# A change to a kernel

A Trainium2 kernel in raw Bass. Each change is traced through the code before it is run; then its result is given, and at the end why.

## The inputs

From the reference program:

~~~python
D_MODEL = 2048
BATCH = 1
SEQ = 256
DEPTH = 2
CHUNK = 64
N_MIXERS = 2
N_A = (DEPTH + N_MIXERS - 1) // N_MIXERS
N_B = DEPTH // N_MIXERS
NORM_EPS = 1e-6
SGU_BLOCK = 128
SGU_WIDTH = 2 * D_MODEL
SGU_GROUPS = 16
SGU_GROUP_DIM = SGU_WIDTH // SGU_GROUPS
MLA_HEADS = 16
Q_LORA_RANK = 448
KV_LORA_RANK = 512
QK_NOPE_DIM = 128
QK_ROPE_DIM = 64
V_HEAD_DIM = 128
MLA_WIDTH = MLA_HEADS * V_HEAD_DIM
ROPE_THETA = 10000.0
Q_BLOCK = 128
DEPTH_2 = 1
HG_HEADS = 8
HG_KDIM = 128
HG_VDIM = 128
HG_QF = HG_HEADS * HG_KDIM
HG_WIDTH = HG_HEADS * HG_VDIM
HG_CHUNK = 64
AT_HEADS = 16
AT_KV_HEADS = 2
AT_HEAD_DIM = 64
AT_GROUP = AT_HEADS // AT_KV_HEADS
AT_WIDTH = AT_HEADS * AT_HEAD_DIM
AT_KV_WIDTH = AT_KV_HEADS * AT_HEAD_DIM
WINDOW = 128
BLOCK = 128
D_FF = 4 * D_MODEL
EPS = 1e-6
SPLIT_SIZES = (HG_QF, HG_QF, HG_WIDTH, HG_WIDTH, AT_WIDTH, AT_KV_WIDTH, AT_KV_WIDTH, D_MODEL, D_MODEL)
D_IN = sum(SPLIT_SIZES)
_drawn_inputs = setup_inputs
def setup_inputs(seed=0):
    out = dict(first_inputs(seed))
    for name, value in second_inputs(seed + 1).items():
        if name != "x":
            out[name + "_2"] = value
    return out
def setup_inputs(seed=0):
    import zlib
    import numpy as np
    out = dict(_drawn_inputs(seed))
    spreads = {}
    factors = {'ada_b': 2.765,
     'sgu_norm_g': 5.411,
     'sgu_b_s': 4.506,
     'mla_q_norm_g': 7.779,
     'mla_kv_norm_g': 3.465,
     'q_norm_2': 3.831,
     'k_norm_2': 5.216,
     'sinks_2': 27.317}
    for name, (base, spread) in spreads.items():
        noise = np.random.default_rng([zlib.crc32(name.encode()), seed]).standard_normal(out[name].shape)
        drawn = base * np.exp(spread * noise) if base else spread * noise
        out[name] = __import__('jax').numpy.asarray(drawn.astype(out[name].dtype))
    for name, factor in factors.items():
        out[name] = (out[name] * factor).astype(out[name].dtype)
    return out
~~~

## The kernel

This version passes the check below. Parts that the changes do not touch are left out, as marked.

~~~python
from contextlib import ExitStack, contextmanager
import concourse.bass as bass
import numpy as np
from concourse import mybir
ALU = mybir.AluOpType
ACT = mybir.ActivationFunctionType
F32 = mybir.dt.float32
F32R = mybir.dt.float32r
BF16 = mybir.dt.bfloat16
U32 = mybir.dt.uint32
AX = mybir.AxisListType.X
P = 128
T = 2
S = 256
D = 2048
KT = D // P
W2 = 4096
NB = 512
EPS = 1e-6
RAWS = 4
CHUNKS = 4
CW = 1024
AHEAD = 3
LAND = 64
# ... lines 25 to 49 left out
class Count:
    def __init__(self, base=0):
        self.base, self.each, self.turn = base, 0, None
    def at(self, more=0):
        v = self.base + more
        return v if self.turn is None else self.turn * self.each + v
class Counts:
    def __init__(self):
        self.by = {k: Count() for k in ("raw", "chunk", "acc", "stg", "tg", "ada", "nrm", "dv", "ac", "po", "head", "swa", "hg", "sq", "kept")}
        self.raw, self.chunk, self.acc, self.stg, self.tg, self.ada, self.nrm, self.dv, self.ac, self.po, self.head, self.swa, self.hg, self.sq, self.kept = self.by.values()
@contextmanager
def turns(eng, n, n_turns, **each):
# ... lines 62 to 66 left out
    wrong = {k: c.base - start[k] for k, c in n.by.items() if c.base - start[k] != c.each and not (k == "raw" and c.base == start[k])}
    assert not wrong, wrong
    for k, c in n.by.items():
        c.turn, c.base = None, start[k] + n_turns * c.each
# ... lines 71 to 79 left out
def build(nc, d, out):
    ctx = ExitStack()
    with ctx:
        def sb(name, shape, dt=F32):
            return ctx.enter_context(nc.sbuf_tensor(name, shape, dt))
        def sem(name):
            return ctx.enter_context(nc.semaphore(name))
        x = sb("x", [P, T, D])
        a_hi, a_lo = sb("a_hi", [P, KT, S], F32R), sb("a_lo", [P, KT, S], F32R)
        v = sb("v", [P, T, W2])
        y = sb("y", [P, T, D])
        raw = sb("raw", [P, RAWS, 2 * CW])
# ... lines 92 to 94 left out
        acc = sb("acc", [P, NB])
# ... lines 96 to 98 left out
        cond = sb("cond", [P, KT])
        hscale = sb("hscale", [P, KT])
        gpost = sb("gpost", [P, KT])
        ones = sb("ones", [P, 1])
# ... lines 103 to 105 left out
        with nc.sbuf_tensor("ws", [P, 16, P], F32) as ws, nc.sbuf_tensor("wt", [P, 16, P], F32) as wt, \
                nc.sbuf_tensor("gain", [P, W2], F32) as gain:
# ... lines 108 to 112 left out
            kt_all = ov("kt_all", [P, 2, S])
            v_at = ov("v_at", [P, T, P])
            rows = ov("rows", [P, 272])
            qt_cur = ov("qt_cur", [P, S])
            swa_s = ov("swa_s", [P, 384])
            swa_pt = ov("swa_pt", [P, 384])
            h_qf = ov("h_qf", [P, 2, T, P])
            h_k, h_g, h_v, h_gate = (ov(k, [P, T, P]) for k in ("h_k", "h_g", "h_v", "h_gate"))
            h_junk = over.enter_context(nc.sbuf_tensor("h_junk", [P, T, P], BF16))
            h_cum = ov("h_cum", [P, S])
            h_e = ov("h_e", [P, 4, S])
            h_a, h_kt = ov("h_a", [P, T, P]), ov("h_kt", [P, T, P])
            h_s = ov("h_s", [P, 3, P])
            nrm = ov("nrm", [P, 3, T, 18])
            w_nm, w_sum, w_es, w_rec = (ov(k, [P, T]) for k in ("w_nm", "w_sum", "w_es", "w_rec"))
            h_n = ov("h_n", [P, 3, T])
        b_hi, b_lo = sb("b_hi", [P, KT, S], F32R), sb("b_lo", [P, KT, S], F32R)
# ... lines 130 to 135 stand in the diff
        tick = sb("tick", [P, RAWS + 1])
        m_qn, m_kn, m_kr, m_qr, m_t = (y[:, 0, k * S:(k + 1) * S] for k in range(5))
        m_v = y[:, 0, 5 * S:6 * S].rearrange("p (t c) -> p t c", t=T)
        m_s, m_pt = y[:, 1, 0:384], y[:, 1, 384:768]
        m_max, m_sum, m_rec = y[:, 1, 768:770], y[:, 1, 770:772], y[:, 1, 772:774]
        m_t2 = y[:, 1, 1024:1024 + S]
        ident = cst[:, C_ID:C_ID + P]
        tri = cst[:, C_TRI:C_TRI + P]
        ps = ctx.enter_context(nc.psum_tensor("ps", [P, 8, NB], F32))
        landed = [sem(f"raw_landed{k}") for k in range(RAWS)]
        raw_free, hi_ready, lo_ready, chunk_used = (sem(k) for k in ("raw_free", "hi_ready", "lo_ready", "chunk_used"))
        acc_free, stage_free = sem("acc_free"), sem("stage_free")
        small_landed, x_landed, gain_landed, rows_landed = (sem(k) for k in ("small_landed", "x_landed", "gain_landed", "rows_landed"))
        set_up = sem("set_up")
        vec_turned, vec_kept, cond_ready = sem("vec_turned"), sem("vec_kept"), sem("cond_ready")
        ada_acc, ada_summed, ada_kept = sem("ada_acc"), sem("ada_summed"), sem("ada_kept")
        t_turned, t_kept, t_hi, t_lo = (sem(k) for k in ("t_turned", "t_kept", "t_hi", "t_lo"))
        n_ss, n_var, n_sd, n_rstd, n_out = (sem(k) for k in ("n_ss", "n_var", "n_sd", "n_rstd", "n_out"))
        v_ready, ln_done, sp_turned, sp_kept, sp_mixed, vm_act, vm_vec = (sem(k) for k in ("v_ready", "ln_done", "sp_turned", "sp_kept", "sp_mixed", "vm_act", "vm_vec"))
        gain_cols, gate_rows, x_updated = sem("gain_cols"), sem("gate_rows"), sem("x_updated")
        dv_step, ac_step, po_step = sem("dv_step"), sem("ac_step"), sem("po_step")
        c_ready, kr_ready, kr_kept = sem("c_ready"), sem("kr_ready"), sem("kr_kept")
        m_proj, m_evac, m_roped, m_scored, m_maxed, m_exped, m_turned, m_ptk, m_pv, m_rcp, m_out = (
            sem(k) for k in ("m_proj", "m_evac", "m_roped", "m_scored", "m_maxed", "m_exped", "m_turned", "m_ptk", "m_pv", "m_rcp", "m_out"))
        y_ready = sem("y_ready")
        q_cur, w_scored, w_maxed, w_exped, w_turned, w_ptk, w_pv, w_rcp, w_out = (
            sem(k) for k in ("q_cur", "w_scored", "w_maxed", "w_exped", "w_turned", "w_ptk", "w_pv", "w_rcp", "w_out"))
        h_in, h_fg, h_log, h_turned, h_cumk, h_diff, h_exp, h_prod, h_amm, h_am, h_ktk, h_upd, h_st, h_om, h_sq, h_v1, h_sd1, h_done = (
            sem(f"h_{k}") for k in ("in", "fg", "log", "turned", "cumk", "diff", "exp", "prod", "amm", "am", "ktk", "upd", "st", "om", "sq", "v1", "sd1", "done"))
# ... lines 165 to 170 stand in the diff
        block = ctx.enter_context(nc.Block())
        def kslab(w, r, col, width=NB, kts=4):
            return w.rearrange("(k p) n -> p k n", p=P)[:, kts * r:kts * (r + 1), bass.ds(col, width)]
        def load(sp, n, *parts):
            k = n.raw.base % RAWS
            sp.wait_ge(raw_free, n.raw.at(1))
            for place, source, adds in parts:
                sp.dma_start(place(raw[:, k, :]), source).then_inc(landed[k], adds)
            n.raw.base += 1
        def whole(kts=4, width=NB):
            return lambda s: s[:, 0:kts * width].rearrange("p (k n) -> p k n", k=kts)
        def sp_block(sp, n, w, col, k0=0, slabs=4, ada=None, half=0):
            for g in range(slabs):
                load(sp, n, (whole(), kslab(w, k0 + g, col), LAND))
                if ada is not None and g % 2:
                    load(sp, n, (whole(), kslab(ada[0], 2 * half + g // 2, ada[1]), LAND))
        def sp_pairs(sp, n, w, col, n_turns, k0=0, slabs=4, ada=None):
            per = 8 * slabs // 4 + (4 if ada is not None else 0)
            with turns(sp, n, n_turns, raw=per) as i:
                for b in range(2):
                    a = None if ada is None else (ada[0], i * NB + ada[1])
                    sp_block(sp, n, w, i * (2 * NB) + (col + b * NB), k0, slabs, a, b)
        @block.sync
        def _(sp):
            n = Counts()
            sp.wait_ge(set_up, 2)
            sp.dma_start(cst[:, :], d["constants"]).then_inc(small_landed, 16)
            ra, rb = tf[:, 0, 0:P], tf[:, 0, P:2 * P]
            small = [
                (ra[A_C:A_C + 16], d["c"].rearrange("a (r q) -> (a r) q", q=P)),
                (ra[A_PRE:A_PRE + 32], d["pre_g"].rearrange("a (r q) -> (a r) q", q=P)),
                (ra[A_POST:A_POST + 32], d["post_g"].rearrange("a (r q) -> (a r) q", q=P)),
                (ra[A_MIX:A_MIX + 16], d["norm_mix_2"].rearrange("a (r q) -> (a r) q", q=P)),
                (ra[A_FFN:A_FFN + 16], d["norm_ffn_2"].rearrange("a (r q) -> (a r) q", q=P)),
                (ra[A_KVG:A_KVG + 4], d["mla_kv_norm_g"].rearrange("a (r q) -> (a r) q", q=P)),
                (rb[B_ADA:B_ADA + 96], d["ada_b"].rearrange("a (r q) -> (a r) q", q=P)),
                (rb[B_BS:B_BS + 16], d["sgu_b_s"].rearrange("a g t -> (a g) t")),
                (rb[B_QG:B_QG + 4, 0:112], d["mla_q_norm_g"].rearrange("a (r q) -> (a r) q", q=112)),
            ]
            for place, source in small:
                sp.dma_start(place, source).then_inc(small_landed, 16)
# ... lines 212 to 222 stand in the diff
                b = 3 + 2 * j
                sp_pairs(sp, n, m, col, 2, k0=k0, ada=(ada1, b * NB) if b < 11 else (ada0, 2 * D + (b - 11) * NB))
            w = d["mla_w_in"][0]
            for g in range(8):
                if g < 4:
                    load(sp, n, (lambda s: whole()(s)[:, :, 0:448], kslab(w, g, 0, 448), LAND))
                else:
                    load(sp, n, (whole(), kslab(w, g - 4, 448), LAND))
                if g % 2:
                    load(sp, n, (whole(), kslab(ada1, g // 2, 11 * NB), LAND))
            wk = w.rearrange("(k p) n -> p k n", p=P)
            load(sp, n, (lambda s: whole(16, P)(s)[:, :, 0:64], wk[:, :, 960:1024], 16),
                 (lambda s: whole(16, P)(s)[:, :, 64:96], wk[:, :, 992:1024], 16),
                 (lambda s: whole(16, P)(s)[:, :, 96:128], wk[:, :, 960:992], 32))
            uq = d["mla_w_uq"][0].rearrange("(k p) n -> p k n", p=112)
            ukv = d["mla_w_ukv"][0].rearrange("(k p) n -> p k n", p=P)
            with turns(sp, n, 4, raw=8) as i:
                for j in range(4):
                    q0 = i * (4 * 192) + j * 192
                    load(sp, n,
                         (lambda s: whole()(s)[0:112, :, 0:192], uq[:, :, bass.ds(q0, 192)], 16),
                         (lambda s: whole()(s)[0:112, :, 192:224], uq[:, :, bass.ds(q0 + 160, 32)], 16),
                         (lambda s: whole()(s)[0:112, :, 224:256], uq[:, :, bass.ds(q0 + 128, 32)], 16),
                         (lambda s: whole()(s)[:, :, 256:512], ukv[:, :, bass.ds(i * 1024 + j * 256, 256)], 16))
                    load(sp, n, (whole(), kslab(w, j, i * NB + 1024), LAND))
            sp_pairs(sp, n, d["mla_w_out"][0], 0, 2)
            w = d["w_in_2"][0]
            for g in range(2):
                load(sp, n, (whole(8, 256), kslab(w, g, 5120, 256, 8), LAND))
            for b in range(2):
                sp_block(sp, n, w, 4096 + b * NB)
            wg = w.rearrange("(k p) n -> p k n", p=P)
            for half in range(2):
                with turns(sp, n, 4, raw=8) as i:
                    for g in range(4):
                        c0 = i * P + half * 512
                        load(sp, n, *((lambda s, q=q: whole()(s)[:, :, q * P:(q + 1) * P],
                                       wg[:, 4 * g:4 * g + 4, bass.ds(c0 + q * 1024, P)], 16) for q in range(4)))
                    sp_block(sp, n, w, i * NB + (5376 + half * D))
            for m in ("w_hg_out_2", "w_at_out_2"):
                for b in range(4):
                    sp_block(sp, n, d[m][0], b * NB, slabs=2)
            sp_pairs(sp, n, d["w_out_2"][0], 0, 2)
            for c in range(5):
                if c < 4:
                    sp_pairs(sp, n, d["w_up_2"][0], c * D, 2)
                if c:
                    sp_pairs(sp, n, d["w_down_2"][0], 0, 2, k0=4 * (c - 1))
            o = out.rearrange("b (t p) n -> p (b t) n", p=P)
            for b in range(4):
                sp.wait_ge(stage_free, 2 + STAGED - 8 + 2 * (b + 1))
                sp.dma_start(o[:, :, b * NB:(b + 1) * NB], x[:, :, b * NB:(b + 1) * NB]).then_inc(stored, 16)
            sp.wait_ge(stored, 64)
        def hi_next(act, n, ahead=AHEAD):
            q = n.chunk.base + ahead
            r = raw_of(q)
            here = LAND * (r // RAWS + 1)
            if n.raw.turn is not None:
                here = n.raw.turn * (LAND // RAWS * n.raw.each) + here
            act.wait_ge(landed[r % RAWS], here)
            act.wait_ge(chunk_used, n.chunk.at(ahead + 1))
            nc.scalar.activation(hi[:, q % CHUNKS, :], raw[:, r % RAWS, q % 2 * CW:(q % 2 + 1) * CW],
                                 ACT.Copy).then_inc(hi_ready, 1)
# ... lines 286 to 290 left out
        def act_result(act, n, dst, func=ACT.Copy, aset=None, width=NB):
            act.wait_ge(chunk_used, n.chunk.at(CHUNKS))
            for t in range(T):
                s = n.acc.base // 2 % 2 if aset is None else aset
                if dst is None:
                    act.wait_ge(stage_free, n.stg.at(t + 1))
                to = stage[:, t, :] if dst is None else dst(t)
                nc.scalar.activation(to, ps[:, 2 * s + t, 0:width], func).then_inc(acc_free, 1)
            n.acc.base += 2
            if dst is None:
                n.stg.base += 2
        def mla_out(act, n, i, j):
            act.wait_ge(m_pv, n.head.at(1))
            act.wait_ge(m_rcp, n.head.at())
            for t in range(T):
                nc.scalar.activation(v[:, t, bass.ds(i * NB + (D + j * P), P)], ps[:, 6 + t, 384:512], ACT.Copy,
                                     scale=m_rec[:, t:t + 1]).then_inc(m_out, 1)
        def act_pairs(act, n, n_turns, dst, func=ACT.Copy, raws=8, last=False):
            add = dict(raw=raws, chunk=16, acc=4, stg=0 if dst else 4)
            with turns(act, n, n_turns, **add) as i:
# ... lines 311 to 334 left out
        def act_split(act, n, groups, dst, w=P, scale=None, modulated=False, fresh=False):
            for g in range(groups):
# ... lines 337 to 344 left out
                    act.wait_ge(chunk_used, n.chunk.base + CHUNKS)
                if scale is None:
                    ins = nc.scalar.activation(dst[0:w, 2 * g:2 * g + 2, :], source.rearrange("p (k s) -> p k s", k=2), ACT.Copy)
                else:
                    for e in range(2):
                        ins = nc.scalar.activation(dst[0:w, 2 * g + e, :], source[:, e * S:(e + 1) * S], ACT.Copy, scale=scale(2 * g + e))
                ins.then_inc(t_hi, 1)
                n.tg.base += 1
        @block.scalar
        def _(act):
            n = Counts()
            for t in range(T):
                act.dma_start(x[:, t, :], d["x"][0, t * P:(t + 1) * P, :]).then_inc(x_landed, 16)
            act.dma_start(ws[:, :, :], d["sgu_w_s"][0].rearrange("g t s -> t g s")).then_inc(ws_landed, 16)
            act.wait_ge(vec_kept, 1)
            nc.scalar.activation(cond[:, :], va[:, A_C:A_C + KT], ACT.Silu).then_inc(cond_ready, 1)
            act.wait_ge(x_landed, 32)
# ... lines 362 to 367 stand in the diff
                    n.chunk.base += 1
            for k in range(AHEAD):
                hi_next(act, n, k)
            act.dma_start(gain[:, :], d["sgu_norm_g"][0].partition_broadcast(P)).then_inc(gain_landed, 16)
            for b in range(2):
                act_result(act, n, lambda t: v[:, t, b * NB:(b + 1) * NB], ACT.Gelu)
            act_pairs(act, n, 3, lambda i, b, t: v[:, t, bass.ds(i * (2 * NB) + (b + 2) * NB, NB)], ACT.Gelu, raws=12)
            act_root(act, n)
            act_pairs(act, n, 2, lambda i, b, t: y[:, t, bass.ds(i * (2 * NB) + b * NB, NB)], ACT.Gelu, raws=12)
            for g in range(8):
                act.wait_ge(sp_mixed, 2 * g + 1)
                for e in range(2):
                    gg = 2 * g + e
                    ins = nc.scalar.activation(v[:, 0, gg * S:(gg + 1) * S], ps[:, 4 + g % 2, e * S:(e + 1) * S],
                                               ACT.Identity, bias=vb[:, B_BS + gg:B_BS + gg + 1])
                ins.then_inc(vm_act, 1)
            act_pairs(act, n, 2, None, ACT.Silu, raws=12)
            act_blocks_turning(act, n, b_hi, ACT.Gelu)
            act_pairs(act, n, 2, None, ACT.Silu, raws=12)
            act_blocks_turning(act, n, a_hi, ACT.Copy, lambda b, t: y[:, t, b * NB:(b + 1) * NB])
# ... lines 388 to 405 left out
            act_split(act, n, 2, b_hi, 112, scale=lambda k: vb[0:112, B_QG + k:B_QG + k + 1])
            act_split(act, n, 2, b_hi[:, 4:8, :], scale=lambda k: va[:, A_KVG + k:A_KVG + k + 1])
            with turns(act, n, 4, raw=8, chunk=16, acc=2, head=4) as i:
                for j in range(4):
                    act_steps(act, n, 1)
                    act.wait_ge(chunk_used, n.chunk.at(CHUNKS + 1))
                    nc.scalar.activation(m_qn, ps[:, 4, 0:S], ACT.Copy).then_inc(m_evac, 1)
                    nc.scalar.activation(m_kn, ps[:, 5, 0:S], ACT.Copy).then_inc(m_evac, 1)
                    act_steps(act, n, 1)
                    act.wait_ge(m_pv, n.head.at(1))
                    nc.scalar.activation(m_v, ps[:, 5, S:2 * S].rearrange("p (t c) -> p t c", t=T), ACT.Copy).then_inc(m_evac, 1)
# ... lines 417 to 436 left out
            act_split(act, n, 8, a_hi, scale=lambda k: va[:, A_MIX + k:A_MIX + k + 1])
# ... lines 438 to 457 left out
            for half in range(2):
                with turns(act, n, 4, raw=8, chunk=16, acc=4, swa=2, hg=1) as i:
                    for e in range(2):
# ... lines 461 to 471 left out
                        for t in range(T):
                            nc.scalar.activation(y[:, t, bass.ds(i * P + (1024 + half * 512 + e * 64), 64)],
                                                 ps[:, 6, t * 64:(t + 1) * 64], ACT.Copy, scale=w_rec[:, t:t + 1]).then_inc(w_out, 1)
# ... lines 475 to 482 left out
                    nc.scalar.activation(h_v[:, :, :], part(2), ACT.Copy).then_inc(acc_free, 2)
# ... lines 484 to 488 left out
                    nc.scalar.activation(h_cum[:, :], ps[:, 5, 0:S], ACT.Copy).then_inc(h_cumk, 1)
                    act.wait_ge(h_diff, n.hg.at(1))
                    nc.scalar.activation(h_e[:, 0, :], h_d[:, 0, :], ACT.Exp).then_inc(h_exp, 1)
                    nc.scalar.activation(h_e[:, 1, :], h_d[:, 0, :], ACT.Exp, scale=-1.0).then_inc(h_exp, 1)
                    nc.scalar.activation(h_e[:, 2, :], h_cum[:, :], ACT.Exp).then_inc(h_exp, 1)
                    nc.scalar.activation(h_e[:, 3, :], h_d[:, 1, :], ACT.Exp, scale=-1.0).then_inc(h_exp, 1)
                    act_steps(act, n, 3)
                    act.wait_ge(h_amm, n.hg.at(1))
                    nc.scalar.activation(h_kt[:, :, :], ps[:, 7, 0:S].rearrange("p (t c) -> p t c", t=T), ACT.Copy).then_inc(h_ktk, 1)
# ... lines 498 to 517 left out
            act_split(act, n, 8, a_hi, scale=lambda k: va[:, A_FFN + k:A_FFN + k + 1])
# ... lines 519 to 523 left out
            act_blocks_turning(act, n, a_hi, ACT.Copy)
            for b in range(4):
                act_steps(act, n, 8, last=(b == 3))
                act_result(act, n, None)
            assert n.stg.base == STAGED
        def lo_next(dve, n, ahead=AHEAD):
            q = n.chunk.base + ahead
            r = raw_of(q)
            dve.wait_ge(hi_ready, n.chunk.at(ahead + 1))
            nc.vector.tensor_tensor(lo[:, q % CHUNKS, :], raw[:, r % RAWS, q % 2 * CW:(q % 2 + 1) * CW],
                                    hi[:, q % CHUNKS, :].bitcast(F32), ALU.subtract).then_inc(lo_ready, 1)
            if q % 2:
                raw_done(dve, n)
        def raw_done(dve, n):
            k = n.raw.base % RAWS
            nc.vector.memset(tick[:, k:k + 1], 0.0).then_inc(raw_free, 1)
            n.raw.base += 1
        def then(dve, n, ins):
# ... lines 542 to 560 stand in the diff
            raw_done(dve, n)
        def ada_keep(dve, n, layer, col):
            dve.wait_ge(ada_summed, n.ada.at(1))
            nc.vector.tensor_copy(mod[:, layer, bass.ds(col, 4)], ps[:, 7, 0:4]).then_inc(ada_kept, 1)
            n.ada.base += 1
        def dve_steps(dve, n, k, last=False, ada=False):
            for s in range(k):
                if not last or s < k - AHEAD:
                    lo_next(dve, n)
                if ada and n.chunk.base % 4 == 0:
                    ada_sum(dve, n, n.chunk.base // 4 % 4)
                n.chunk.base += 1
        def dve_norm(dve, n, width):
            n.sq.base += 2
            dve.wait_ge(n_ss, n.sq.base)
            nc.vector.tensor_scalar(var[:, :], ss[:, :], 1.0 / width, EPS, ALU.mult, ALU.add).then_inc(n_var, 1)
            dve.wait_ge(n_sd, n.nrm.base + 1)
# ... lines 578 to 580 left out
        def dve_split(dve, n, groups, hi_to, lo_to, w=P, scale=None):
            for g in range(groups):
# ... lines 583 to 585 left out
                if scale is None:
                    ins = nc.vector.tensor_tensor(lo_to[0:w, k:k + 2, :], bank.rearrange("p (k s) -> p k s", k=2),
                                                  hi_to[0:w, k:k + 2, :].bitcast(F32), ALU.subtract)
                else:
                    for e in range(2):
                        ins = nc.vector.scalar_tensor_tensor(out=lo_to[0:w, k + e, :], in0=bank[:, e * S:(e + 1) * S], scalar=scale(k + e),
# ... lines 592 to 594 left out
        def dve_split_modulated(dve, n, groups, hi_to, lo_to, scale, shift):
# ... lines 596 to 601 left out
            for g in range(first, first + groups):
# ... lines 603 to 605 left out
                for e in range(2):
                    k = 2 * (g - first) + e
                    ins = nc.vector.tensor_scalar(tf[:, g % 2, e * S:(e + 1) * S], ps[:, 4 + g % 2, e * S:(e + 1) * S],
                                                  scale(k), shift(k), ALU.mult, ALU.add)
# ... lines 610 to 615 left out
        def dve_pairs(dve, n, n_turns, raws=8, stats=None, ada=None):
            add = dict(raw=raws, chunk=16, acc=4, ada=1 if ada else 0, dv=15 if ada else 0)
            with turns(dve, n, n_turns, **add) as i:
                for b in range(2):
                    dve_steps(dve, n, 8, ada=ada is not None)
# ... lines 621 to 629 left out
        def dve_blocks_turning(dve, n, hi_to, lo_to, ada=None):
            for b in range(4):
                for e in range(2):
                    dve_steps(dve, n, 3, ada=ada is not None)
                    g = 2 * b + e
                    dve_split(dve, n, 1, hi_to[:, 2 * g:2 * g + 2, :], lo_to[:, 2 * g:2 * g + 2, :])
                dve_steps(dve, n, 2, ada=ada is not None)
# ... lines 637 to 639 left out
        def layer_in(dve, n, layer):
            then(dve, n, nc.vector.scalar_tensor_tensor(
                out=hscale[:, :], in0=mod[:, layer, 16:32], scalar=1.0, in1=va[:, A_PRE + 16 * layer:A_PRE + 16 * layer + 16],
                op0=ALU.add, op1=ALU.mult))
            dve_split_modulated(dve, n, 8, a_hi, a_lo, scale=lambda k: hscale[:, k:k + 1], shift=lambda k: mod[:, layer, k:k + 1])
        def layer_out(dve, n, layer):
            dve_norm(dve, n, D)
            dve.wait_ge(gate_rows, layer + 1)
            for t in range(T):
                then(dve, n, nc.vector.scalar_tensor_tensor(out=y[:, t, :], in0=y[:, t, :], scalar=rstd[:, t:t + 1],
                     in1=ps[:, 4:8, :].rearrange("p a b -> p (a b)"), op0=ALU.mult, op1=ALU.mult))
            for t in range(T):
                ins = nc.vector.tensor_tensor(x[:, t, :], x[:, t, :], y[:, t, :], ALU.add)
            ins.then_inc(x_updated, 1)
        def gate_cols(dve, n, layer):
            nc.vector.tensor_tensor(gpost[:, :], mod[:, layer, 32:48], va[:, A_POST + 16 * layer:A_POST + 16 * layer + 16],
                                    ALU.mult).then_inc(gain_cols, 1)
        @block.vector
        def _(dve):
            n = Counts()
            dve.wait_ge(vec_turned, 1)
            nc.vector.tensor_copy(va[:, :], ps[:, 4, 0:A_ROWS]).then_inc(vec_kept, 1)
            nc.vector.tensor_copy(vb[:, :], ps[:, 4, P:P + B_ROWS]).then_inc(vec_kept, 1)
            norm_x(dve, n)
# ... lines 664 to 674 stand in the diff
                nc.vector.tensor_tensor(mod[:, 0, k4], mod[:, 0, k4], vb[:, B_ADA + 4 * i:B_ADA + 4 * i + 4], ALU.add)
                then(dve, n, nc.vector.tensor_tensor(mod[:, 0, c4], mod[:, 0, c4], vb[:, B_ADA + 16 + 4 * i:B_ADA + 20 + 4 * i], ALU.add))
                then(dve, n, nc.vector.scalar_tensor_tensor(out=hscale[:, k4], in0=mod[:, 0, c4], scalar=1.0,
                     in1=va[:, A_PRE + 4 * i:A_PRE + 4 * i + 4], op0=ALU.add, op1=ALU.mult))
                dve_split_modulated(dve, n, 2, a_hi[:, k4, :], a_lo[:, k4, :], scale=lambda k: hscale[:, 4 * i + k:4 * i + k + 1],
                                    shift=lambda k: mod[:, 0, 4 * i + k:4 * i + k + 1])
                for k in range(4):
                    lo_next(dve, n, 0)
                    n.chunk.base += 1
            for k in range(AHEAD):
                lo_next(dve, n, k)
            def stats(block):
                dve.wait_ge(acc_free, n.acc.at(4))
                for t in range(T):
                    nc.vector.bn_stats(cnt[:, t, bass.ds(block, 1), :], v[:, t, bass.ds(block * NB, NB)])\
                        .then_inc(v_ready, 1)
            for g in range(4):
# ... lines 692 to 703 left out
            nc.vector.tensor_scalar(var[:, :], agg[:, :].rearrange("p (t k) -> p t k", k=2)[:, :, 1], 1.0, EPS, ALU.mult, ALU.add).then_inc(n_var, 1)
# ... lines 705 to 708 left out
            with turns(dve, n, 2, raw=12, chunk=16, acc=4, ada=1, dv=15) as i:
                for b in range(2):
                    for q in range(4):
                        dve_steps(dve, n, 2, ada=True)
                        piece = vflat[:, bass.ds(i * W2 + (4 * b + q) * NB, NB)]
# ... lines 714 to 717 left out
            for g in range(8):
                dve.wait_ge(sp_mixed, 2 * g + 2)
                for e in range(2):
                    gg = 2 * g + e
                    ins = nc.vector.tensor_scalar(v[:, 1, gg * S:(gg + 1) * S], ps[:, 6 - 3 * (g % 2), e * S:(e + 1) * S],
                                                  vb[:, B_BS + gg:B_BS + gg + 1], None, ALU.add)
# ... lines 724 to 729 left out
            dve.wait_ge(ada_kept, 1 + n.ada.base)
            nc.vector.tensor_tensor(mod[:, 0, 32:48], mod[:, 0, 32:48], vb[:, B_ADA + 32:B_ADA + 48], ALU.add)
            then(dve, n, nc.vector.tensor_tensor(mod[:, 1, 0:44], mod[:, 1, 0:44], vb[:, B_ADA + 48:B_ADA + 92], ALU.add))
# ... lines 733 to 738 left out
            dve.wait_ge(ada_kept, 1 + n.ada.base)
            then(dve, n, nc.vector.tensor_tensor(mod[:, 1, 44:48], mod[:, 1, 44:48], vb[:, B_ADA + 92:B_ADA + 96], ALU.add))
# ... lines 741 to 750 left out
            def rotate(bank, c0, to, signal):
                nc.vector.tensor_tensor(m_t[0:64], ps[0:64, bank, c0:c0 + S], cst[0:64, C_ROPE:C_ROPE + S], ALU.mult)
                then(dve, n, nc.vector.tensor_tensor(m_t2[0:64], ps[64:128, bank, c0:c0 + S], cst[64:128, C_ROPE:C_ROPE + S], ALU.mult))
                nc.vector.tensor_tensor(to, m_t[0:64], m_t2[0:64], ALU.add).then_inc(signal, 1)
            dve.wait_ge(chunk_used, n.chunk.base + CHUNKS)
            rotate(6, 0, m_kr[0:64], kr_kept)
            dve_split(dve, n, 2, b_hi, b_lo, 112, scale=lambda k: vb[0:112, B_QG + k:B_QG + k + 1])
            dve_split(dve, n, 2, b_hi[:, 4:8, :], b_lo[:, 4:8, :], scale=lambda k: va[:, A_KVG + k:A_KVG + k + 1])
# ... lines 759 to 763 left out
            with turns(dve, n, 4, raw=8, chunk=16, acc=2, head=4, dv=12) as i:
                for j in range(4):
# ... lines 766 to 773 left out
                    then(dve, n, nc.vector.scalar_tensor_tensor(out=m_s, in0=ps[:, 6, 0:384], scalar=MLA_SCALE,
                         in1=cst[:, C_MASK:C_MASK + 384], op0=ALU.mult, op1=ALU.add))
# ... lines 776 to 787 left out
            dve_split(dve, n, 8, a_hi, a_lo, scale=lambda k: va[:, A_MIX + k:A_MIX + k + 1])
            def head_squares(k):
                h0, h1 = HEADS[k]
                dve.wait_ge(acc_free, n.acc.base + 4)
                sq = v[:, :, W2 - NB:W2 - NB + 64 * (h1 - h0)]
                then(dve, n, nc.vector.tensor_tensor(sq, y[:, :, 64 * h0:64 * h1], y[:, :, 64 * h0:64 * h1], ALU.mult))
                for t in range(T):
                    ins = nc.vector.tensor_reduce(nrm[:, 0, t, h0:h1], sq[:, t, :].rearrange("p (h c) -> p h c", c=64), AX, ALU.add)
                then(dve, n, ins)
                nc.vector.tensor_scalar(nrm[:, 0, :, h0:h1], nrm[:, 0, :, h0:h1], 1.0 / 64, EPS, ALU.mult, ALU.add).then_inc(q_ss, 1)
# ... lines 798 to 815 left out
            def heads_kept(first, last):
                for g in range(first, last):
                    dve.wait_ge(q_turned, g + 1)
                    to = qt_all[:, 2 * g - 2:2 * g, :] if g else kt_all[:, :, :]
                    nc.vector.tensor_copy(to, ps[:, 4 + g % 2, :].rearrange("p (k s) -> p k s", k=2)).then_inc(q_kept, 1)
# ... lines 821 to 834 left out
            nc.vector.tensor_scalar(oml, lb, -1.0, 1.0, ALU.mult, ALU.add).then_inc(lb_ready, 1)
# ... lines 836 to 847 left out
            for half in range(2):
                if half:
                    heads_kept(3, 5)
                with turns(dve, n, 4, raw=8, chunk=16, acc=4, swa=2, hg=1, dv=9) as i:
                    for e in range(2):
# ... lines 853 to 856 left out
                        then(dve, n, nc.vector.scalar_tensor_tensor(out=swa_s[:, :], in0=cst[:, C_DIST:C_DIST + 384], scalar=slope,
                             in1=ps[:, 4, 0:384], op0=ALU.mult, op1=ALU.add))
# ... lines 859 to 863 left out
                        then(dve, n, nc.vector.tensor_tensor(w_sum[:, :], w_sum[:, :], w_es[:, :], ALU.add))
# ... lines 865 to 885 left out
                    nc.vector.memset(tick[:, RAWS:RAWS + 1], 0.0)
# ... lines 887 to 891 left out
                    then(dve, n, nc.vector.scalar_tensor_tensor(out=h_s[:, 1, :], in0=h_s[:, 0, :], scalar=h_e[:, 2, 127:128],
                         in1=ps[:, 6, 256:384], op0=ALU.mult, op1=ALU.add))
                    nc.vector.scalar_tensor_tensor(out=h_s[:, 2, :], in0=h_s[:, 1, :], scalar=h_e[:, 2, 191:192],
                                                   in1=ps[:, 7, 384:512], op0=ALU.mult, op1=ALU.add).then_inc(h_st, 1)
                    dve_steps(dve, n, 2)
                    dve.wait_ge(h_sq, 2 * n.hg.at(1))
                    nc.vector.tensor_scalar(h_n[:, 0, :], h_n[:, 0, :], 1.0 / P, EPS, ALU.mult, ALU.add).then_inc(h_v1, 1)
# ... lines 899 to 914 left out
            dve_split(dve, n, 8, a_hi, a_lo, scale=lambda k: va[:, A_FFN + k:A_FFN + k + 1])
# ... lines 916 to 930 left out
            with turns(pool, n, n_turns, acc=4, stg=4) as i:
                for b in range(2):
                    pool_take(pool, n, lambda t: op(t, lambda base: bass.ds(i * (2 * NB) + (base + b * NB), NB)))
        def tt(out_, a, b, op):
            return nc.gpsimd.tensor_tensor(out_, a, b, op)
        @block.gpsimd
        def _(pool):
            n = Counts()
            pool.sem_inc(raw_free, RAWS)
            pool.sem_inc(chunk_used, CHUNKS)
            pool.sem_inc(acc_free, 4)
            pool.sem_inc(stage_free, 2)
            for first in (ada_kept, m_pv, h_done, w_scored):
                pool.sem_inc(first, 1)
            pool.sem_inc(m_out, 2)
            pool.sem_inc(w_out, 2)
            nc.gpsimd.memset(tf[:, :, :], 0.0).then_inc(set_up, 1)
# ... lines 948 to 955 stand in the diff
                    pool.wait_ge(ln_scaled, i * 8 + (q + 1))
                    piece = vflat[:, bass.ds(i * W2 + q * NB, NB)]
                    tt(piece, piece, gain[:, q * NB:(q + 1) * NB], ALU.mult).then_inc(ln_done, 1)
            pool.wait_ge(vm_act, 8)
            pool.wait_ge(vm_vec, 8)
            for t in range(T):
                tt(v[:, t, 0:D], v[:, t, 0:D], y[:, t, :], ALU.mult).then_inc(vu_done, 1)
            pool.wait_ge(vu_done, 2)
            for c in range(2):
                for k in range(c == 0, 2):
                    pool_pairs(pool, n, 2, lambda t, at: tt(v[:, t, at(c * D)], v[:, t, at(c * D)], stage[:, t, :], ALU.mult))
            n.acc.base += 8
            pool_pairs(pool, n, 2, lambda t, at: tt(y[:, t, at(0)], y[:, t, at(0)], stage[:, t, :], ALU.add))
            n.acc.base += 4
            with turns(pool, n, 4, acc=2) as i:
                pool.wait_ge(acc_free, n.acc.at(6))
                for t in range(T):
                    o = v[:, t, bass.ds(i * NB + D, NB)]
                    tt(o, o, v[:, t, bass.ds(i * NB, NB)], ALU.mult).then_inc(y_ready, 1)
# ... lines 975 to 979 left out
            for half in range(2):
                pool.wait_ge(q_kept, (3, 5)[half])
                with turns(pool, n, 4, swa=2, hg=1, po=1, acc=4) as i:
# ... lines 983 to 988 left out
                    tt(h_f[:, :, :], h_f[:, :, :], wide(oml[:, cols]), ALU.mult).then_inc(po_step, 1)
                    n.po.base += 1
                    pool.wait_ge(po_step, n.po.at())
                    tt(h_f[:, :, :], h_f[:, :, :], wide(lb[:, cols]), ALU.add).then_inc(h_fg, 1)
                    pool.wait_ge(h_fg, n.hg.at(1))
                    tt(h_k[:, :, :], ones[:, :].unsqueeze(1).broadcast_to([P, T, P]), h_f[:, :, :], ALU.subtract).then_inc(h_kf, 1)
                    pool.wait_ge(h_in, 3 * n.hg.at() + 3)
                    tt(h_gate[:, :, :], h_gate[:, :, :], wide(rows[:, 0:P]), ALU.mult).then_inc(h_gn, 1)
                    n.hg.base += 1
                    n.acc.base += 4
            for b in range(4):
                c = slice(b * NB, (b + 1) * NB)
                pool_take(pool, n, lambda t: tt(v[:, t, c], v[:, t, c], stage[:, t, :], ALU.mult))
            for b in range(4):
                c, e = slice(b * NB, (b + 1) * NB), slice(D + b * NB, D + (b + 1) * NB)
                pool_take(pool, n, lambda t: tt(v[:, t, e], v[:, t, e], stage[:, t, :], ALU.mult))
                pool.wait_ge(stage_free, n.stg.at(2))
                for t in range(T):
                    tt(v[:, t, c], v[:, t, c], v[:, t, e], ALU.add).then_inc(y_ready, 1)
            add_x = lambda t, at: tt(x[:, t, at(0)], x[:, t, at(0)], stage[:, t, :], ALU.add)
            pool_pairs(pool, n, 2, add_x)
            for c in range(5):
                if c < 4:
                    pool_pairs(pool, n, 2, lambda t, at: tt(v[:, t, at(c % 2 * D)], stage[:, t, :], stage[:, t, :], ALU.mult))
# ... lines 1013 to 1021 left out
            mm(out_, x_hi, w_lo, start=False, stop=False)
            return mm(out_, x_lo, w_hi, start=False, stop=stop)
        def pe_chunk(pe, n, x2, s, k0, kts, width, first, last):
            pe.wait_ge(lo_ready, n.chunk.at(1))
            c = n.chunk.base % CHUNKS
            for t in range(T):
                for j in range(kts):
                    w = slice(j * (CW // kts), j * (CW // kts) + width)
                    ins = three(ps[:, 2 * s + t, 0:width], x2[0][:, k0 + j, t * P:(t + 1) * P], x2[1][:, k0 + j, t * P:(t + 1) * P],
                                hi[:, c, w], lo[:, c, w], first and j == 0, last and j == kts - 1)
            ins.then_inc(chunk_used, 1)
            n.chunk.base += 1
        def pe_block(pe, n, x2, kts=KT, k0=0, step=2, width=NB, extra=None):
            pe.wait_ge(acc_free, n.acc.at(2))
            s = n.acc.base // 2 % 2
            for c in range(kts // step):
                pe_chunk(pe, n, x2, s, k0 + c * step, step, width, c == 0, (c + 1) * step == kts)
# ... lines 1039 to 1049 stand in the diff
            with turns(pe, n, n_turns, chunk=16, acc=4, ada=int(ada)):
                pe_block(pe, n, x2)
                pe_block(pe, n, x2, extra={6: lambda: pe_ada(pe, n)} if ada else None)
        def pe_turn(pe, n, groups, src, w=P, modulated=False, wait=True):
            for g in range(groups):
                if g >= 2 and modulated:
                    pe.wait_ge(t_kept, n.kept.base - 1)
                elif g >= 2:
                    pe.wait_ge(t_lo, n.tg.base - 1)
                n.kept.base += int(modulated)
                for e in range(2):
                    for t in range(T):
                        a = src(t, 2 * g + e)
                        ins = nc.tensor.transpose(ps[0:w, 4 + n.tg.base % 2, e * S + t * P:e * S + (t + 1) * P], a, ident)
                ins.then_inc(t_turned, 1)
                n.tg.base += 1
            if wait:
                pe.wait_ge(t_lo, n.tg.base)
        def pe_blocks_turning(pe, n, x2, src, ready, ada=False):
            for b in range(4):
# ... lines 1070 to 1080 left out
                if ada and b % 2:
                    extra[6] = lambda: pe_ada(pe, n)
                pe_block(pe, n, x2, extra=extra)
            pe.wait_ge(t_lo, n.tg.base)
        def pe_gate_rows(pe, layer):
            pe.wait_ge(gain_cols, layer + 1)
            for k in range(KT):
                ins = nc.tensor.matmul(ps[:, 4 + k // 4, k % 4 * P:(k % 4 + 1) * P], gpost[:, k:k + 1].broadcast_to([P, P]), ident,
                                       start=True, stop=True)
            ins.then_inc(gate_rows, 1)
        def cols(buf, k0=0):
            return lambda t, k: buf[:, t, k0 + k * P:k0 + (k + 1) * P]
        @block.tensor
        def _(pe):
            n = Counts()
            mm = nc.tensor.matmul
            A, B = (a_hi, a_lo), (b_hi, b_lo)
            pe.wait_ge(small_landed, 160)
            nc.tensor.transpose(ps[:, 4, 0:A_ROWS], tf[0:A_ROWS, 0, 0:P], cst[0:A_ROWS, C_ID:C_ID + A_ROWS])
            nc.tensor.transpose(ps[:, 4, P:P + B_ROWS], tf[0:B_ROWS, 0, P:2 * P], cst[0:B_ROWS, C_ID:C_ID + B_ROWS]).then_inc(vec_turned, 1)
            pe.wait_ge(vec_kept, 2)
# ... lines 1102 to 1109 stand in the diff
                    pe.wait_ge(ada_kept, 1 + n.ada.base)
                    for g in range(4):
                        for e in range(4):
                            ins = nc.tensor.transpose(ps[:, 4 + g, e * P:(e + 1) * P], ws[:, 4 * g + e, :], ident)
                        ins.then_inc(sp_turned, 1)
                for b in range(2):
                    for c in range(2):
                        pe_chunk(pe, n, A, b, 4 * i + 2 * c, 2, NB, i == c == 0, i == 3 and c == 1)
            n.acc.base += 4
            pe.wait_ge(sp_kept, 4)
            pe_pairs(pe, n, A, 3, ada=True)
            pe_pairs(pe, n, A, 2, ada=True)
            pe.wait_ge(wt_zero, 1)
            for g in range(8):
                for t in range(T):
                    pe.wait_ge(ln_done, 8 * (t + 1))
                    if g >= 2:
# ... lines 1127 to 1144 left out
            pe_block(pe, n, A, extra={6: lambda: pe_ada(pe, n)})
# ... lines 1146 to 1328 left out
~~~

## The check

Each version is built for the chip and then run in the instruction-level simulator with its race detector on. The run must end, and the outputs must be finite and agree with the reference within bounds. A version can fail by a data race, a semaphore race, a deadlock, NaN or inf, wrong values, a read of memory that it has not written, or a refusal by the build. The simulator fills memory that was never written with NaN and refuses most reads of bytes that still belong to an earlier tile.

## Change 1, to the kernel above

~~~diff
--- before.py
+++ after.py
@@ -130,6 +130,7 @@
         h_q, h_f, kdup = h_qf[:, 0, :, :], h_qf[:, 1, :, :], h_qf
         oml, lb = tf[:, :, :].rearrange("p a b -> p (a b)"), stage[:, :, :].rearrange("p a b -> p (a b)")
         h_d = acc[:, :].rearrange("p (a b) -> p a b", a=2)
+        prod, acc3 = v[:, 0, 0:2 * NB].rearrange("p (a n) -> p a n", a=2), v[:, 1, 0:2 * NB].rearrange("p (a n) -> p a n", a=2)
         acc2 = stage[:, 0, :]
         vflat = v[:, :, :].rearrange("p t n -> p (t n)")
         junk = stage[:, :, :].rearrange("p t n -> p (t n)").bitcast(BF16)
@@ -165,6 +166,7 @@
         q_ss, q_sd, q_normed, q_turned, q_kept, q_rows = (sem(k) for k in ("q_ss", "q_sd", "q_normed", "q_turned", "q_kept", "q_rows"))
         stored, ws_landed, ln_scaled = sem("stored"), sem("ws_landed"), sem("ln_scaled")
         vu_done = sem("vu_done")
+        prod_ready, prod_added = sem("prod_ready"), sem("prod_added")
         lb_diff, lb_exp, h_gn, h_kf = (sem(k) for k in ("lb_diff", "lb_exp", "h_gn", "h_kf"))
         wt_zero, h_a_zero = sem("wt_zero"), sem("h_a_zero")
         lb_ready = sem("lb_ready")
@@ -212,11 +214,15 @@
             w = d["sgu_w_in"][0]
             ada0, ada1 = d["ada_w"][0], d["ada_w"][1]
             for i in range(4):
-                for b in range(2):
-                    for r in range(4):
-                        load(sp, n, (whole(), kslab(ada0, r, (i + 4 * b) * NB), LAND))
-                for b in range(2):
-                    load(sp, n, (whole(), kslab(w, i, W2 + b * NB), LAND))
+                for j in range(10):
+                    old = n.raw.base - RAWS
+                    if old >= 0:
+                        sp.wait_ge(prod_ready, old // 10 * 8 + min(old % 10, 7) + 1)
+                    if j < 8:
+                        load(sp, n, (whole(), kslab(ada0, j % 4, (i + 4 * (j // 4)) * NB), LAND))
+                    else:
+                        load(sp, n, (whole(), kslab(w, i, W2 + (j - 8) * NB), LAND))
+            sp.wait_ge(prod_ready, 32)
             sp_pairs(sp, n, w, W2 + 2 * NB, 3, ada=(ada1, 0))
             wo = d["sgu_w_out"][0]
             for j, (m, col, k0) in enumerate(((w, 0, 0), (w, 2 * W2, 0), (w, D, 0), (w, 2 * W2 + D, 0), (wo, 0, 0), (wo, 0, 4))):
@@ -362,6 +368,17 @@
             act_squares(act, n, lambda t: x[:, t, :])
             act_root(act, n)
             for i in range(4):
+                for m in range(8):
+                    r, a = 10 * i + m, m % 4
+                    act.wait_ge(landed[r % RAWS], LAND * (r // RAWS + 1))
+                    if a:
+                        if 3 * (2 * i + m // 4) + a > 2:
+                            act.wait_ge(prod_added, 3 * (2 * i + m // 4) + a - 2)
+                        to = prod[:, (m // 4 + a) % 2, :]
+                    else:
+                        act.wait_ge(ada_kept, 1 + max(0, 2 * i + m // 4 - 1))
+                        to = acc3[:, m // 4, :]
+                    nc.scalar.activation(to, raw[:, r % RAWS, 3 * NB:4 * NB], ACT.Copy, scale=cond[:, 4 * a + 3:4 * a + 4]).then_inc(prod_ready, 1)
                 act_split(act, n, 2, a_hi[:, 4 * i:4 * i + 4, :], modulated=True, fresh=True)
                 for k in range(4):
                     hi_next(act, n, 0)
@@ -542,19 +559,19 @@
             ins.then_inc(dv_step, 1)
             n.dv.base += 1
             dve.wait_ge(dv_step, n.dv.at())
-        def ada_sum(dve, n, a, acc=acc):
+        def ada_sum(dve, n, a, acc=acc, tiles=4):
             k = n.raw.base % RAWS
             here = LAND * (n.raw.base // RAWS + 1)
             if n.raw.turn is not None:
                 here = n.raw.turn * (LAND // RAWS * n.raw.each) + here
             dve.wait_ge(landed[k], here)
-            for j in range(4):
+            for j in range(tiles):
                 w, c = raw[:, k, j * NB:(j + 1) * NB], cond[:, 4 * a + j:4 * a + j + 1]
                 if a == j == 0:
                     then(dve, n, nc.vector.tensor_scalar(acc[:, :], w, c, None, ALU.mult))
                     continue
                 ins = nc.vector.scalar_tensor_tensor(out=acc[:, :], in0=w, scalar=c, in1=acc[:, :], op0=ALU.mult, op1=ALU.add)
-                if a == j == 3:
+                if a == 3 and j == tiles - 1:
                     ins.then_inc(ada_acc, 1)
                 else:
                     then(dve, n, ins)
@@ -664,11 +681,11 @@
             dve.wait_ge(cond_ready, 1)
             for i in range(4):
                 for a in range(4):
-                    ada_sum(dve, n, a)
-                ada_sum(dve, n, 0, acc2)
+                    ada_sum(dve, n, a, acc, 3)
+                ada_sum(dve, n, 0, acc2, 3)
                 ada_keep(dve, n, 0, 4 * i)
                 for a in range(1, 4):
-                    ada_sum(dve, n, a, acc2)
+                    ada_sum(dve, n, a, acc2, 3)
                 ada_keep(dve, n, 0, 16 + 4 * i)
                 dve.wait_ge(ada_kept, 1 + n.ada.base)
                 k4, c4 = slice(4 * i, 4 * i + 4), slice(16 + 4 * i, 20 + 4 * i)
@@ -948,8 +965,14 @@
             nc.gpsimd.memset(ones[:, :], 1.0).then_inc(set_up, 1)
             pool.wait_ge(set_up, 2)
             nc.gpsimd.memset(wt[64:128, :, 0:64], 0.0).then_inc(wt_zero, 1)
+            pool.wait_ge(wt_zero, 1)
+            for k in range(8):
+                for a in range(1, 4):
+                    pool.wait_ge(prod_ready, 4 * k + a + 1)
+                    if 3 * k + a > 1:
+                        pool.wait_ge(prod_added, 3 * k + a - 1)
+                    tt(acc3[:, k % 2, :], acc3[:, k % 2, :], prod[:, (k + a) % 2, :], ALU.add).then_inc(prod_added, 1)
             n.acc.base = 16 + 8
-            pool.wait_ge(wt_zero, 1)
             pool.wait_ge(gain_landed, 16)
             with turns(pool, n, 2) as i:
                 for q in range(8):
@@ -1039,11 +1062,15 @@
                 if extra and c in extra:
                     extra[c]()
             n.acc.base += 2
-        def pe_ada(pe, n, acc=acc):
+        def pe_ada(pe, n, acc=acc, other=None):
             pe.wait_ge(ada_acc, n.ada.at(1))
+            if other is not None:
+                pe.wait_ge(prod_added, 3 * (n.ada.base + 1))
             pe.wait_ge(ada_kept, n.ada.at(1))
             for q in range(4):
-                ins = nc.tensor.matmul(ps[:, 7, q:q + 1], acc[:, q * P:(q + 1) * P], ones[:, :], start=True, stop=True)
+                ins = nc.tensor.matmul(ps[:, 7, q:q + 1], acc[:, q * P:(q + 1) * P], ones[:, :], start=True, stop=other is None)
+                if other is not None:
+                    ins = nc.tensor.matmul(ps[:, 7, q:q + 1], other[:, q * P:(q + 1) * P], ones[:, :], start=False, stop=True)
             ins.then_inc(ada_summed, 1)
             n.ada.base += 1
         def pe_pairs(pe, n, x2, n_turns, ada=False):
@@ -1102,8 +1129,8 @@
             pe.wait_ge(n_out, 2)
             for i in range(4):
                 pe_turn(pe, n, 2, cols(y, 4 * i * P), modulated=True, wait=False)
-                pe_ada(pe, n)
-                pe_ada(pe, n, acc2)
+                pe_ada(pe, n, acc, acc3[:, 0, :])
+                pe_ada(pe, n, acc2, acc3[:, 1, :])
                 pe.wait_ge(t_lo, n.tg.base)
                 if i == 3:
                     pe.wait_ge(ws_landed, 16)
~~~

### Trace

1. Hunks in order.
- H1: views `prod` = `v[:, 0, 0:1024]` and `acc3` = `v[:, 1, 0:1024]`, each [P, 2, 512].
- H2: semaphores `prod_ready`, `prod_added`.
- H3 (SP): same 40 loads in the same order, with new waits on `prod_ready` and a final wait for 32.
- H4 (ACT): eight scaled copies per `i` from `raw[:, r % RAWS, 3*NB:4*NB]` into `prod` or `acc3`; waits on `landed`, `prod_added`, `ada_kept`.
- H5, H6 (DVE): `ada_sum` takes `tiles`; the opening loop uses 3.
- H7 (Pool): 24 adds of `prod` into `acc3`; the `wt_zero` wait moves up.
- H8, H9 (PE): `pe_ada` adds a second matmul from `acc3` into `ps[:, 7, q:q+1]`.

2. H3, reuse of raw slots. Load r = 10i + j overwrites the slot of `old = r - 4`. ACT's copy of raw 10i + m is increment number 8i + m + 1 of `prod_ready`. For old = 0 the wait is 1, for old = 7 and for old = 8, 9 it is 8, for old = 10 it is 9, for old = 35 (r = 39) it is 24 + 5 + 1 = 30. Load 40 reuses the slot of raw 36 (count 31) and load 41 that of raw 37 (count 32); `sp.wait_ge(prod_ready, 32)` covers both. ACT is the only incrementer and reaches 32. The ACT read is protected.

3. H4, the landed wait. r = 0 waits `landed[0] >= 64`, r = 10 waits `landed[2] >= 192`, r = 37 waits `landed[1] >= 640`. Can a later load on the same slot fill the count early? Load r + 4 is issued only after copy r has completed (step 2), so the count is exact. `whole()` gives 4 × 512 columns, so `3*NB:4*NB` is k-tile 3 of slab a, matching `cond[:, 4*a+3]`.

4. H4, the read of `cond` on ACT. `cond` is written by `nc.scalar.activation(cond[:, :], ..., ACT.Silu).then_inc(cond_ready, 1)` on ACT. Before the change the printed reader is DVE, behind `dve.wait_ge(cond_ready, 1)`. The new copies take it as `scale=` on ACT with no `act.wait_ge(cond_ready, 1)`. The Trainium skill, "VectorE: DVE Perf Modes", warns that a same-engine read-after-write is not safe without a semaphore, and names a ScalarE accumulator output used as the next op's `scale`. Does another wait order it? The waits before the first copy:
- `x_landed >= 32`: DMAs issued before the Silu; no order.
- `landed[0] >= 64`: load 0 waits only on `raw_free >= 1`, preset by Pool; no order.
- `ada_kept >= 1`: preset by Pool; no order.
- the waits inside `act_squares` and `act_root`: the bodies are left out.

5. The chain through the norm. `dve_norm` prints `dve.wait_ge(n_ss, ...)`, then increments `n_var`, then waits `n_sd`. So DVE waits for increments of `n_ss` from the squares, which ACT issues after the Silu, and `act_root` sits between `n_var` and `n_sd`. The Trainium skill, "PSUM — Partial Sum Buffer", states the ScalarE queue is strict FIFO. A completed later ACT instruction, seen by DVE and signalled back through `n_var`, puts ACT's root behind the Silu. The wait on `n_var` in `act_root` is not printed; the printed counts on the DVE side require that handshake. The printed lines therefore show no certain race, and a residual doubt stays.

6. H4 against H7, the two `prod` slots. With k = 2i + m//4, write g = 3k + a goes to slot (k + a) % 2, which equals g % 2 since 3k ≡ k. The sequence g = 1, 2, 3, 4 uses slots 1, 0, 1, 0. Write g waits `prod_added >= g - 2`, the add that read the same slot; g = 24 waits 22. Pool's add g waits `prod_ready >= 4k + a + 1`, and the copy (k, a) is number 4k + a + 1: (0,1) gives 2, (7,3) gives 32. That count also includes the a = 0 write of `acc3`. Add g waits `prod_added >= g - 1`, which orders Pool's read-modify-write chain. All operands are SBUF, legal on Pool.

7. `acc3` reuse. ACT's a = 0 write for group k waits `ada_kept >= 1 + max(0, k - 1)`. k = 0, 1 need 1 (preset). k = 2 needs 2, the keep of group 0, which followed `ada_summed >= 1`, the matmuls reading `acc3[:, 0]`, which followed `prod_added >= 3`. k = 7 needs 7, the keep of group 5, same slot. PE waits `prod_added >= 3*(n.ada.base + 1)`: 3 for group 0, 24 for group 7. No `turns` is active there, so `base` is the true index.

8. `v` as backing store. The first ordinary write is `act_result` into `v[:, t, 0:NB]`, after `chunk_used >= n.chunk.at(CHUNKS)`, i.e. after PE's last opening chunk completes. MATMULs complete in program order, so the last `pe_ada` is done, and it waited for `prod_added >= 24`. Every `prod` and `acc3` slot is written by ACT before its first read.

9. H5, H6. With `tiles=3`, `ada_acc` is raised at a = 3, j = 2, once per group. Later calls keep 4 tiles, so `dv=15` per turn holds. Outside `turns`, `n.dv.base` simply counts fewer steps. `raw_done` is unchanged.

10. H8, PSUM. Per q: start on column q, then accumulate on column q at once. The next start clears the bank's bits but not data, and column q is already finished. Each group is closed before the next opens; the sum is acc + acc3 over partitions, all 16 k-tiles.

11. Deadlock. At i = 0: copies 0 to 3 need loads 0 to 3, free. Load 4 needs `prod_ready >= 1` and DVE's `raw_done` of raw 0, which needs `cond_ready` and `norm_x`, fed by ACT work earlier than the copies. Copies 4 to 7 follow. Load 8 needs count 5, load 9 count 6. ACT then enters `act_split` and `hi_next`, as DVE finishes keeps 0 and 1, which need `prod_added >= 6`, reachable from eight copies. At i = 1: load 10 needs count 7, load 12 needs count 8 and raw 8 freed by `lo_next`, after ACT's `hi_next` of i = 0, earlier in ACT's stream. Copy m = 0 needs `ada_kept >= 2`, m = 4 needs 3, both raised in i = 0. Load 14 needs count 9, the copy of raw 10. Pool's loop precedes its `gain_landed` wait, and that DMA comes after all 32 copies. No cycle appears.

12. Semaphores. Two more, each with a single incrementing engine and monotone waits. No SBUF growth.

13. Weighing. Counts, slots, PSUM flags and the waits are consistent on first, middle and last trips. The riskiest new access is ACT's read of `cond` as `scale`, which has no direct wait and is likely ordered by the `n_ss` and `n_var` handshake of `dve_norm` before `act_root`. Next is the overwrite of `acc3`, closed by `act.wait_ge(ada_kept, 1 + max(0, 2 * i + m // 4 - 1))`. The forecast is a pass.

Verdict before the run: it passes the check (chance of passing: 70 in 100).

### Result

The version passed the check.

## Why change 1 passed

A near version failed with a data race:

~~~text
RaceCondition: Serialization hazard (Pool instruction with Q7 core 0 writing SBUF partitions 64-79 then Pool instruction with Q7 core 4 writing SBUF partitions 64-79): the earlier instruction is Pool instruction #7 and engine Pool is only synchronized with Pool instructions through #6 when the current instruction issues; two Q7 cores both reading, or both writing, the same 16 SBUF partitions at the same time can corrupt data and hang the Pool engine (seen on trn2 hardware). Make the Pool engine wait for the earlier instruction's completion before it issues the current one.
Earlier instruction:
[cut]
~~~

From that version to this one:

~~~diff
--- before.py
+++ after.py
@@ -966,4 +966,5 @@
             pool.wait_ge(set_up, 2)
             nc.gpsimd.memset(wt[64:128, :, 0:64], 0.0).then_inc(wt_zero, 1)
+            pool.wait_ge(wt_zero, 1)
             for k in range(8):
                 for a in range(1, 4):
@@ -973,5 +974,4 @@
                     tt(acc3[:, k % 2, :], acc3[:, k % 2, :], prod[:, (k + a) % 2, :], ALU.add).then_inc(prod_added, 1)
             n.acc.base = 16 + 8
-            pool.wait_ge(wt_zero, 1)
             pool.wait_ge(gain_landed, 16)
             with turns(pool, n, 2) as i:
~~~

The weakest place is the new Pool loop's predecessor on the same engine. `nc.gpsimd.memset(wt[64:128, :, 0:64], 0.0)` starts at partition 64. Q7 cores are counted from the operand's start partition, so core 0 writes partitions 64-79. The first `tt(acc3[:, k % 2, :], ...)` starts at partition 0, so core 4 writes 64-79. The tensors differ but the partitions are the same.

The rule comes from the message: two cores must not both write, or both read, the same 16 partitions at once. The Trainium skill, "GPSIMD Engine Reference", agrees that consecutive Pool instructions are no barrier between cores.

`pool.wait_ge(wt_zero, 1)`, directly after the memset, keeps it right. The first add's only other wait is `prod_ready >= 2`, raised by ACT. No printed line ties that count to `wt_zero`, and the `prod_added` wait is skipped at k = 0, a = 1.

The near version left the `wt_zero` wait below the loop. There it had protected the original kernel, whose next printed Pool instruction was the `gain` multiply. With 24 adds inserted above it, the first add issued unordered. The message is cut before naming the two instructions, but its cores and partitions fit this pair: the `wt` memset is the only Pool instruction before the loop that starts at partition 64, and the first add is the next one after it. The hazard is real on trn2; a run on the chip is not run.

The trace in hindsight. Steps 2, 6, 7 and 11 decided it, and their counts recompute. The trace missed the risk that the near version shows: step 1 noted "the `wt_zero` wait moves up", no step tested it, and step 13 ranked `cond` riskiest.

Step 4 is false in "load 0 waits only on `raw_free >= 1`": SP first waits `set_up >= 2`. That still gives no order with the Silu.

Step 5 rested on the left-out bodies of `act_squares` and `act_root` and guessed the `n_var` wait. The pass settles, for the simulator alone, that the `cond` read raises no race and that no deadlock occurs.

To carry over. When new Pool compute instructions are inserted after an existing one, compare their start partitions: where different Q7 cores would both write, or both read, the same 16 partitions, even in different tensors, check that the wait on the earlier instruction's completion stands before the first new instruction.
